# A change to a kernel

A Trainium2 kernel in raw Bass. Each change is traced through the code before it is run; then its result is given, and at the end why.

## The inputs

From the reference program:

~~~python
D_MODEL = 1024
BATCH = 1
SEQ = 256
DEPTH = 1
MIX_WIDTH = D_MODEL
CONV_CH = MIX_WIDTH // 2
RWKV_CH = MIX_WIDTH - CONV_CH
RWKV_HEAD = 64
RWKV_HEADS = RWKV_CH // RWKV_HEAD
CONV_WIDTH = 31
LORA_W = 64
LORA_A = 64
LORA_G = 128
RWKV_PROJ = 3 * RWKV_CH + LORA_W + LORA_A + LORA_G
IN_PROJ = 2 * CONV_CH + RWKV_PROJ
RWKV_SPLITS = [RWKV_CH, 2 * RWKV_CH, 3 * RWKV_CH, 3 * RWKV_CH + LORA_W, 3 * RWKV_CH + LORA_W + LORA_A]
PEER_HEADS = 8
PEER_NKEYS = 128
PEER_EXPERTS = PEER_NKEYS * PEER_NKEYS
PEER_DQ = 256
PEER_TOPK = 16
PEER_CHUNK = 128
RMS_EPS = 1e-6
LN_EPS = 1e-5
GN_EPS = 64e-5
F32 = jnp.float32
HEAD_DIM = 128
DSA_HEADS = 4
MOBA_HEADS = 4
IDX_HEADS = 8
IDX_DIM = 64
DSA_TOPK_MAX = 256
MOBA_BLOCK = 256
MOBA_TOPK = 3
D_FF = -(-8 * D_MODEL // 768) * 256
ROPE_THETA = 10000.0
EPS = 1e-6
NEG = -1e30
DSA_Q_BLOCK = 128
MOBA_Q_BLOCK = 32
DSA_W = DSA_HEADS * HEAD_DIM
MOBA_W = MOBA_HEADS * HEAD_DIM
IN_W = sum(IN_SIZES)
N_MOD = 6
def setup_inputs(seed=0):
    out = dict(first_inputs(seed))
    for name, value in second_inputs(seed + 1).items():
        if name != "x":
            out[name + "_2"] = value
    return out
def setup_inputs(seed=0):
    import zlib
    import numpy as np
    out = dict(_drawn_inputs(seed))
    spreads = {}
    factors = {'norm_mix_g': 4.509,
     'conv_dw_b': 5.268,
     'conv_ln_w': 6.759,
     'conv_ln_b': 6.914,
     'rwkv_w2': 2.905,
     'rwkv_a0': 4.147,
     'rwkv_k_k': 3.416,
     'rwkv_k_a': 3.591,
     'rwkv_gn_w': 7.424,
     'rwkv_gn_b': 7.369,
     'norm_ffn_g': 8.0,
     'g_mix_norm_2': 5.077,
     'g_ffn_norm_2': 4.07,
     'g_q_dsa_2': 8.0,
     'g_k_dsa_2': 8.0,
     'g_q_moba_2': 8.0,
     'g_k_moba_2': 8.0}
    for name, (base, spread) in spreads.items():
        noise = np.random.default_rng([zlib.crc32(name.encode()), seed]).standard_normal(out[name].shape)
        drawn = base * np.exp(spread * noise) if base else spread * noise
        out[name] = __import__('jax').numpy.asarray(drawn.astype(out[name].dtype))
    for name, factor in factors.items():
        out[name] = (out[name] * factor).astype(out[name].dtype)
    return out
~~~

## The kernel

This version passes the check below. Parts that the changes do not touch are left out, as marked.

~~~python
from contextlib import ExitStack
import numpy as np
import concourse.bass as bass
from concourse import mybir
ALU = mybir.AluOpType
ACT = mybir.ActivationFunctionType
F32 = mybir.dt.float32
U32 = mybir.dt.uint32
F32R = mybir.dt.float32r
AX_X = mybir.AxisListType.X
P = 128
D = 1024
KT = D // P
# ... lines 14 to 19 left out
C = 64
NC = T // C
# ... lines 22 to 30 left out
RING = 4
SLOT = KT * 512
# ... lines 33 to 50 left out
SLOTS = {}
# ... lines 52 to 96 left out
def build(nc, xT_in, vecs_in, consts_in, slots_in, experts_in, out):
    with ExitStack() as ctx:
        def sb(name, shape, dt=F32):
            return ctx.enter_context(nc.sbuf_tensor(name, shape, dt))
        def sem(name):
            return ctx.enter_context(nc.semaphore(name))
        psum = [ctx.enter_context(nc.psum_tensor(f"bank{i}", [P, 512], F32)) for i in range(8)]
        ring_at = -(-nc.sbuf_base // 32) * 32
        ring = sb("ring", [P, RING, SLOT])
        xT = sb("xT", [P, KT, T])
        uT = sb("uT", [P, KT, T])
        mixT = sb("mixT", [P, KT, T])
# ... lines 109 to 112 left out
        gain = sb("gain", [P, 4, KT])
        csil = sb("csil", [P, 2, KT, 32])
# ... lines 115 to 119 left out
        ring_r = nc.alloc_sbuf_tensor_at("ring_r", [P, RING, SLOT], F32R, offset=ring_at)
# ... lines 121 to 137 left out
        slot_loaded = [sem(f"slot_loaded{i}") for i in range(RING)]
        slot_used = [sem(f"slot_used{i}") for i in range(RING)]
        def slot(n, width=512, kts=KT, rounded=False):
            return (ring_r if rounded else ring)[:, n % RING, 0:kts * width].rearrange("p (k n) -> p k n", k=kts)
        def wait_slot(eng, n):
            eng.wait_ge(slot_loaded[n % RING], 16 * (n // RING + 1))
        def free_slot(ins, n):
            ins.then_inc(slot_used[n % RING], 1)
        def load_slots(eng, first, last):
            for n in range(first, min(last, NSLOTS)):
                if n >= RING:
                    eng.wait_ge(slot_used[n % RING], n // RING)
                eng.dma_start(ring[:, n % RING, :], slots_in[n]).then_inc(slot_loaded[n % RING], 16)
        def after(name, part=None):
            o, w = SLOTS[name]
            return o + (w if part is None else part) + RING
        def done(eng, ins, s, value):
            ins.then_inc(s, 1)
            eng.wait_ge(s, value)
        class Chain:
            def __init__(self, eng, s):
                self.eng, self.s, self.n = eng, s, 0
            def __call__(self, ins):
                self.n += 1
                done(self.eng, ins, self.s, self.n)
        seq_v, seq_a, seq_g = sem("seq_v"), sem("seq_a"), sem("seq_g")
        chains = {}
        def chain(key, eng, s):
            if key not in chains:
                chains[key] = Chain(eng, s)
            chains[key].eng = eng
            return chains[key]
        GV = [(0, SLOTS[n][0] + i) for n in ("ada", "ada2", "ada3") for i in range(SLOTS[n][1])]
        GV += [(1, SLOTS["mod2"][0] + i) for i in range(12)]
# ... lines 172 to 189 stand in the diff
            pe.wait_ge(gv_out, q + 1)
            for m in range(4):
                col = 4 * q + m
                ins = pe.matmul(psum[7][:, col:col + 1], mrow[:, m * P:(m + 1) * P], ones[:, 0:1],
                                start=True, stop=True)
            ins.then_inc(gv_col, 1)
        def act_mod_row(act, q):
            act.wait_ge(gv_row, q + 1)
# ... lines 198 to 204 stand in the diff
                if q > first:
                    pe_mod_cols(pe, q - 1)
            pe_mod_cols(pe, last - 1)
        c_ready, c_zero, in_ready = sem("c_ready"), sem("c_zero"), sem("in_ready")
        with nc.Block() as block:
            @block.sync
            def _(sp):
                sp.dma_start(vec[:], vecs_in).then_inc(in_ready, 16)
                load_slots(sp, 0, 2)
                sp.dma_start(con[:], consts_in).then_inc(in_ready, 16)
                sp.dma_start(xT[:], xT_in).then_inc(in_ready, 16)
                load_slots(sp, 2, after("ada"))
            @block.scalar
            def _(act):
                act.wait_ge(in_ready, 48)
                act.wait_ge(c_zero, 1)
                act.activation(csil[:, 0, :, 0], vcol("c", 0, 8), ACT.Silu).then_inc(c_ready, 1)
                act.activation(csil[:, 1, :, 0], vcol("c_2", 0, 8), ACT.Silu).then_inc(c_ready, 1)
                for q in range(4):
                    act_mod_row(act, q)
            @block.tensor
            def _(pe):
                pe.wait_ge(c_ready, 2)
                pe_mod(pe, 0, 4)
            @block.vector
            def _(dve):
                v = chain("v", dve, seq_v)
                dve.memset(csil[:], 0.0).then_inc(c_zero, 1)
                for j, e in enumerate((RMS_EPS, LN_EPS, GN_EPS, 1.0)):
                    v(dve.memset(epsc[:, j:j + 1], e))
                dve.wait_ge(in_ready, 48)
                dve.wait_ge(gv_col, 4)
                v(dve.tensor_tensor(mod1[:, 0:16], psum[7][:, 0:16], vcol("ada_b", 0, 16), ALU.add))
                v(dve.scalar_tensor_tensor(gain[:, 0, :], mod1[:, 8:16], 1.0, vcol("norm_mix_g", 0, 8), ALU.add, ALU.mult))
        if STOP == "mod":
            return
        nm_sq, nm_ms, nm_rstd, nm_n, nm_shift = (sem("nm_" + x) for x in ("sq", "ms", "rstd", "n", "shift"))
        shifted = [0]
        norms = [0]
        def inverse_root(act, dst, src, scale, eps, s, value):
            act.activation(dst, src, ACT.Ln, bias=eps, scale=scale).then_inc(s, 1)
            act.wait_ge(s, value)
            return act.activation(dst, dst, ACT.Exp, scale=-0.5)
        def act_squares(act, ready):
            for k in range(KT):
                ready(k)
                act.activation(uT[:, k, :], xT[:, k, :], ACT.Square).then_inc(nm_sq, 1)
        def pe_sum_squares(pe):
            for k in range(KT):
                pe.wait_ge(nm_sq, KT * norms[0] + k + 1)
                ins = pe.matmul(psum[0][:, 0:T], ones, uT[:, k, :], start=(k == 0), stop=(k == KT - 1))
            ins.then_inc(nm_ms, 1)
        class Norm:
# ... lines 258 to 260 left out
            def act(self, act, split):
# ... lines 262 to 265 left out
                for k in range(KT + 2):
                    if k < KT:
                        act.wait_ge(nm_n, KT * self.n + k + 1)
# ... lines 269 to 271 left out
                    if k >= 2 and k % 2:
                        act.wait_ge(nm_shift, shifted[0] - min(k, KT - 1) + k - 2)
# ... lines 274 to 276 left out
            def dve(self, dve, split):
                dve.wait_ge(nm_rstd, 2 * self.n + 2)
                for k in range(KT):
# ... lines 280 to 299 left out
        split_hi, split_lo, split_xhi, split_xlo = (sem("split_" + x) for x in ("hi", "lo", "xhi", "xlo"))
        class Split:
# ... lines 302 to 315 left out
            def weights(self, i, rounded=False):
                n, width, col, _ = self.pieces[i]
                return slot(n, width, self.kts, rounded)[:, :, col:col + P]
            def act_x_pair(self, act, k):
                act.copy(self.xh[:, k:k + 2], self.x[:, k:k + 2]).then_inc(split_xhi, 1)
# ... lines 321 to 328 left out
            def act_hi(self, act, i):
                if i < len(self.pieces):
# ... lines 331 to 333 left out
                    act.copy(self.hi[:, i % self.buffers], self.weights(i)).then_inc(split_hi, 1)
# ... lines 335 to 361 left out
        in_mm, in_ev, in_zero, in_glu = sem("in_mm"), sem("in_ev"), sem("in_zero"), sem("in_glu")
# ... lines 363 to 365 left out
        cv_acc, cv_sq, cv_mm, cv_sd, cv_out = (sem(f"cv_{x}") for x in ("acc", "sq", "mm", "sd", "out"))
        SPLIT = 8
        win = Split([(SLOTS["w_in"][0] + s, 512, col, i) for i, (s, col) in enumerate(w_in_tiles[:SPLIT])],
                    KT, uT, 10496, in_mm)
        with nc.Block() as block:
# ... lines 371 to 378 left out
            def _(pe):
                for i, (s, col) in enumerate(w_in_tiles):
# ... lines 381 to 385 left out
                    else:
# ... lines 387 to 389 left out
                        for k in range(KT):
                            ins = pe.matmul(dst, slot(n)[:, k, col:col + P], uT[:, k, :], start=(k == 0), stop=(k == KT - 1))
# ... lines 392 to 394 left out
                for ct in range(CT):
                    ins = pe.matmul(psum[0][:, 0:T], ones, mixT[:, ct, :], start=(ct == 0), stop=(ct == CT - 1))
# ... lines 397 to 403 left out
            def _(act):
                s0 = SLOTS["w_in"][0]
                mix_norm.act(act, win)
                for i in range(22):
# ... lines 408 to 410 left out
                    if i % 4 == 3 or i == 21:
                        act.sem_inc(slot_used[(s0 + i // 4) % RING], 1)
                    if i < 4:
                        ins = act.copy(ypad[:, i, TAPS - 1:], src)
                    elif i < 8:
                        ins = act.activation(mixT[:, i - 4, :], src, ACT.Sigmoid)
                    else:
                        ins = act.copy(pB[:, i - 8, 1:], src)
                    ins.then_inc(in_ev, 1)
                act.wait_ge(cv_acc, TAPS * CT + CT)
                act.activation(sqc, mixT[:, 0:CT, :], ACT.Square).then_inc(cv_sq, 1)
# ... lines 422 to 424 left out
                act.activation(mixT[:, 0:CT, :], mixT[:, 0:CT, :], ACT.Silu).then_inc(seq_a, 1)
                for q in (4, 5):
                    act_mod_row(act, q)
            @block.vector
            def _(dve):
# ... lines 430 to 434 left out
                for i in range(CT):
                    dve.wait_ge(in_ev, 5 + i)
                    dve.tensor_tensor(ypad[:, i, TAPS - 1:], ypad[:, i, TAPS - 1:], mixT[:, i, :], ALU.mult).then_inc(in_glu, 1)
                for j in range(TAPS):
                    for ct in range(CT):
                        n = j * CT + ct
                        src, wc = ypad[:, ct, j:j + T], vcol("conv_dw_w", n)
                        if j == 0:
                            dve.wait_ge(in_glu, ct + 1)
                            ins = dve.tensor_scalar(mixT[:, ct, :], src, wc, vcol("conv_dw_b", ct), ALU.mult, ALU.add)
                        else:
                            dve.wait_ge(cv_acc, n - CT + 1)
                            ins = dve.scalar_tensor_tensor(mixT[:, ct, :], src, wc, mixT[:, ct, :], ALU.mult, ALU.add)
# ... lines 448 to 451 left out
                for ct in range(CT):
                    dve.tensor_tensor(mixT[:, ct, :], mixT[:, ct, :], mean, ALU.subtract).then_inc(cv_acc, 1)
                dve.tensor_tensor(xs, pB[:, :, 0:T], pB[:, :, 1:T + 1], ALU.subtract)
                dve.wait_ge(cv_sd, 2)
                for ct in range(CT):
                    dve.wait_ge(cv_acc, TAPS * CT + ct + 1)
                    v(dve.scalar_tensor_tensor(mixT[:, ct, :], mixT[:, ct, :], vcol("conv_ln_w", ct), var,
                                               ALU.mult, ALU.mult))
                    dve.tensor_scalar(mixT[:, ct, :], mixT[:, ct, :], vcol("conv_ln_b", ct), None,
                                      ALU.add).then_inc(cv_out, 1)
# ... lines 462 to 464 left out
        BDk, BDb, BDc, BDr, BDv = (area(B0 + i * 2048, CT, NC, 2, C) for i in range(5))
        RH = area(B0 + 10240, CT, NC, 2, C)
        bS = area(B0 + 12288, CT, NC, C)
        gate = area(B0 + 13312, CT, T)
        bv = area(B0 + 14336, CT, T)
        dec = area(B0 + 15360, CT, NC, C + 1)
        T0 = area(B0 + 16400, CT, T)
        T1 = area(B0 + 17424, CT, T)
        T2, T3, T4 = uT[:, 0:4, :], uT[:, 4:8, :], mixT[:, 4:8, :]
# ... lines 474 to 476 left out
        def by_chunk(a):
            return a.rearrange("p c (n t) -> p c n t", n=NC)
        rw = {x: sem("rw_" + x) for x in ("zero", "xs", "th", "sg", "lora", "sigw", "a", "g", "ld", "L", "D", "sq",
                                          "ss", "nrm", "kap", "bs", "ks", "rs", "rk", "bonus", "gout", "ssmax")}
        with nc.Block() as block:
# ... lines 482 to 496 left out
            def _(dve):
                v = chain("v", dve, seq_v)
                for i in (12, 13, *range(12)):
                    dve.scalar_tensor_tensor(xs[:, i, :], xs[:, i, :], vcol("rwkv_mu", i), pB[:, i, 1:T + 1],
                                             ALU.mult, ALU.add).then_inc(rw["xs"], 1)
# ... lines 502 to 509 left out
                for ct in range(CT):
                    dve.tensor_tensor_scan(T3[:, ct, :], cst("chunk"), T2[:, ct, :], 0.0, ALU.mult,
                                           ALU.add).then_inc(rw["L"], 1)
                dve.wait_ge(rw["a"], CT)
                dve.wait_ge(rw["L"], CT)
                for ct in range(CT):
                    v(dve.tensor_scalar(T0[:, ct, :], T1[:, ct, :], -1.0, vcol("rwkv_k_a", ct), ALU.add, ALU.mult))
                v(dve.scalar_tensor_tensor(T0, T0, 1.0, k, ALU.add, ALU.mult))
# ... lines 518 to 524 left out
                dve.sem_inc(rw["ssmax"], 1)
# ... lines 526 to 543 left out
            def _(act):
# ... lines 545 to 554 left out
                for h in range(2):
                    act.wait_ge(rw["g"], h + 1)
                    act.copy(gate[:, 2 * h:2 * h + 2, :], psum[4 - 4 * h][:, :].rearrange("p (c t) -> p c t", c=2)
                             ).then_inc(rw["gout"], 1)
                act_mod_row(act, 6)
# ... lines 560 to 562 left out
                act.activation(bv, bv, ACT.Exp, scale=-0.5).then_inc(rw["nrm"], 1)
                act.wait_ge(rw["zero"], 1)
                for sign in (1, -1):
                    for ct in range(CT):
# ... lines 567 to 569 left out
                        act.activation(dec[:, ct, :, 1:] if sign > 0 else by_chunk(T3)[:, ct], by_chunk(T3)[:, ct],
                                       ACT.Exp, scale=float(sign)).then_inc(rw["D"], 1)
                act_mod_row(act, 7)
                act_mod_row(act, 8)
# ... lines 574 to 576 left out
                for hh in range(2):
                    s = slice(64 * hh, 64 * hh + 64)
                    act.copy(BDc[s, :, :, hh, :], RH[s, :, :, 0, :])
                    act.copy(BDr[s, :, :, hh, :], RH[s, :, :, 1, :])
                    act.copy(BDb[s, :, :, hh, :], bS[s])
                for q in (9, 10, 11):
                    act_mod_row(act, q)
            @block.tensor
            def _(pe):
                n = SLOTS["lora"][0]
                wait_slot(pe, n)
                lora = ring[:, n % RING, :]
# ... lines 589 to 605 left out
                pe_mod_row(pe, 6)
                pe.wait_ge(rw["g"], 2)
                pe.sem_inc(slot_used[n % RING], 1)
# ... lines 609 to 615 left out
                pe_mod_cols(pe, 6)
                pe_mod_row(pe, 7)
# ... lines 618 to 622 left out
                    if ct % 2:
                        ins.then_inc(rw["bonus"], 1)
                pe_mod_cols(pe, 7)
                pe_mod(pe, 8, 12)
        if STOP == "prep":
            return
        def bdm(at):
            return area(at, CT, P)
        names = ["Po", "Q", "QT", "N", "RB", "RK", "tb", "tk"]
        mat = {n: bdm(i * 512) for i, n in enumerate(names)}
        RP, WM = ([area(4608 + (2 * j + i) * 1024, CT, 2, P) for j in range(2)] for i in range(2))
        Ss = area(4096, CT, C)
        Vs = area(4352, CT, C)
        Us = area(8704, CT, C)
        Rn = area(B0 + 18448, CT, C)
        st = area(B0 + 18704, 3, NC, CT)
        yT = T0
        Ybd = uT[:, :, :].rearrange("p a (d x) -> p (a d) x", d=2).rearrange("p (c e) x -> p c e x", c=NC)
        yn = area(B0 + 17424, NC, CT, C)
        sq = area(512, NC, CT, C)
        rc_mm, rc_ev, rc_zero, rc_half, rc_sum, rc_var, rc_sd = (sem(f"rc_{x}") for x in ("mm", "ev", "zero", "half", "sum", "var", "sd"))
        def two(bank, n=P):
            return psum[bank][:, 0:2 * n].rearrange("p (c x) -> p c x", c=2)
        class Steps:
            (G1, G3, G2, TV, P2, M2, TB, TK, L1R, L1W, L2R, L2W, L3R, L3W, RN, Q_, QT_, Z_, Q2T, Y_, U_, S_,
             Y) = range(23)
            COUNT = 2 * 23
        S = Steps
        NEEDS = {S.P2: S.G3, S.M2: S.G3, S.L1R: S.M2, S.L1W: S.M2, S.L2R: S.L1W, S.L2W: S.L1W, S.L3R: S.L2W,
# ... lines 652 to 657 stand in the diff
                g = chain("g", pool, seq_g)
                for n in names:
                    if n not in ("tb", "tk"):
                        g(pool.memset(mat[n][0:64, :, C:P], 0.0))
                        g(pool.memset(mat[n][64:128, :, 0:C], 0.0))
                for a in (RP[0][:, :, 0, :], WM[0][:, :, 0, :], RP[1][:, :, 1, :], WM[1][:, :, 1, :]):
                    g(pool.memset(a[0:64, :, C:P], 0.0))
# ... lines 665 to 682 stand in the diff
                        n = base + 2 * k + h
                        need = max(n - 5, base + 2 * NEEDS[k] + h + 1 if k in NEEDS else 0, 0)
                        if need > 0:
                            pe.wait_ge(rc_ev, need)
                        return n % 6
                    def products(k, terms, n=P):
                        for h in HALVES:
                            b = begin(k, h)
                            for j in range(2):
                                for i, (l, r_) in enumerate(terms):
                                    ins = pe.matmul(psum[b][:, j * n:(j + 1) * n], l(2 * h + j), r_(2 * h + j),
                                                    start=(i == 0), stop=(i == len(terms) - 1))
                            ins.then_inc(rc_mm, 1)
                    def flip(k, src):
                        for h in HALVES:
                            b = begin(k, h)
                            for j in range(2):
                                ins = pe.transpose(psum[b][:, j * P:(j + 1) * P], src(2 * h + j), ident)
                            ins.then_inc(rc_mm, 1)
                    def both(a):
                        return lambda ct: a[:, ct].rearrange("p a x -> p (a x)")
                    def part(a, i):
                        return lambda ct: a[:, ct, i, :]
                    def bd(a):
                        return lambda ct: a[:, ct, c].rearrange("p h t -> p (h t)")
                    def m(name):
                        return lambda ct: mat[name][:, ct, :]
                    def rh(lo, hi):
                        return lambda ct: RH[:, ct, c, lo:hi, :].rearrange("p a t -> p (a t)")
                    products(S.G1, [(bd(BDb), rh(0, 2))])
                    products(S.G3, [(bd(BDc), lambda ct: bS[:, ct, c, :])], C)
                    products(S.G2, [(bd(BDk), rh(0, 2))])
# ... lines 715 to 725 stand in the diff
                    products(S.Q_, [(part(WM[1], 0), m("Po"))])
                    products(S.QT_, [(m("Po"), part(WM[1], 0))])
                    products(S.Z_, [(m("QT"), part(RP[1], 0))])
                    products(S.Q2T, [(m("Q"), m("QT"))])
                    products(S.Y_, [(m("Po"), part(RP[0], 0))])
                    products(S.U_, [(part(RP[1], 0), lambda ct: Rn[:, ct, :])], C)
# ... lines 732 to 754 stand in the diff
                v = chain("v", dve, seq_v)
                dve.wait_ge(gv_col, 12)
                dve.tensor_tensor(mod1[:, 16:48], psum[7][:, 16:48], vcol("ada_b", 16, 32),
                                  ALU.add).then_inc(mod1_read, 1)
                dve.wait_ge(mod1_read, 1)
                v(dve.scalar_tensor_tensor(gain[:, 1, :], mod1[:, 32:40], 1.0, vcol("norm_ffn_g", 0, 8), ALU.add, ALU.mult))
                dve.wait_ge(rc_zero, 1)
                halves = [0]
                H = (slice(0, 64), slice(64, 128))
                for c in range(NC):
                    base = c * S.COUNT
                    def begin(k, h):
                        dve.wait_ge(rc_mm, base + 2 * k + h + 1)
                        return (base + 2 * k + h) % 6
                    def tiles(h):
                        return slice(2 * h, 2 * h + 2)
                    def masked(dst, bank, h, head, mask, width=P, off=0):
                        s = H[head]
                        return dve.tensor_tensor(dst[s, tiles(h), head * C:head * C + C], two(bank, width)[s, :, off:off + C],
                                                 cst(mask)[s].unsqueeze(1).to_broadcast([64, 2, C]), ALU.mult)
                    def last(ins):
                        ins.then_inc(rc_ev, 1)
                    def copy(k, dst):
                        for h in HALVES:
                            last(dve.tensor_copy(dst[:, tiles(h)], two(begin(k, h))))
                    def combine(k, dst, a, op):
                        for h in HALVES:
                            last(dve.tensor_tensor(dst[:, tiles(h)], a[:, tiles(h)], two(begin(k, h)), op))
                    def first_power(k, pw, sm, mask, width):
                        for h in HALVES:
# ... lines 785 to 812 left out
                    copy(S.P2, RP[0][:, :, 1, :])
                    copy(S.M2, WM[0][:, :, 1, :])
                    copy(S.TB, mat["tb"])
                    copy(S.TK, mat["tk"])
                    for k, a, old in ((S.L1R, RP, 0), (S.L1W, WM, 0), (S.L2R, RP, 1), (S.L2W, WM, 1)):
                        for h in HALVES:
                            b = psum[begin(k, h)][:, :].rearrange("p (c a x) -> p c a x", c=2, a=2)
                            dve.tensor_copy(a[1 - old][:, tiles(h), 1, :], b[:, :, 1, :])
                            last(dve.tensor_tensor(a[1 - old][:, tiles(h), 0, :], a[old][:, tiles(h), 0, :],
                                                   b[:, :, 0, :], ALU.add))
                    combine(S.L3R, RP[1][:, :, 0, :], RP[0][:, :, 0, :], ALU.add)
                    combine(S.L3W, WM[1][:, :, 0, :], WM[0][:, :, 0, :], ALU.add)
                    for h in HALVES:
                        last(dve.tensor_scalar(Rn[:, tiles(h)], two(begin(S.RN, h), C), -1.0, None, ALU.mult))
                    copy(S.Q_, mat["Q"])
                    copy(S.QT_, mat["QT"])
                    combine(S.Z_, RP[0][:, :, 0, :], RP[1][:, :, 0, :], ALU.subtract)
                    copy(S.Q2T, mat["Po"])
                    combine(S.Y_, RP[1][:, :, 0, :], RP[0][:, :, 0, :], ALU.add)
# ... lines 832 to 835 left out
                    for h in HALVES:
                        dve.tensor_tensor(Ss[:, tiles(h)], Ss[:, tiles(h)], two(banks[h], C), ALU.add).then_inc(rc_sum, 1)
                    for h in HALVES:
                        dve.wait_ge(rc_sum, 2 * c + h + 1)
                        last(dve.tensor_tensor(Ss[:, tiles(h)], Ss[:, tiles(h)],
                                               dec[:, tiles(h), c, C:C + 1].to_broadcast([P, 2, C]), ALU.mult))
                    for h in HALVES:
                        last(dve.tensor_copy(yn[:, c, tiles(h)], two(ybanks[h], C)))
                dve.wait_ge(rc_ev, NC * S.COUNT)
                bc = [P, NC * CT, C]
                flat = lambda a: a.rearrange("p n c i -> p (n c) i")
                mu, vr, sd = (st[:, i].rearrange("p n c -> p (n c)") for i in range(3))
                v(dve.tensor_reduce(mu, flat(yn), AX_X, ALU.add))
                v(dve.tensor_scalar(mu, mu, 1.0 / C, None, ALU.mult))
                v(dve.tensor_tensor(flat(yn), flat(yn), mu.unsqueeze(2).to_broadcast(bc), ALU.subtract))
                v(dve.tensor_tensor(flat(sq), flat(yn), flat(yn), ALU.mult))
                v(dve.tensor_reduce(vr, flat(sq), AX_X, ALU.add))
                v(dve.tensor_scalar(vr, vr, 1.0 / C, GN_EPS, ALU.mult, ALU.add))
                dve.reciprocal(vr, vr).then_inc(rc_var, 1)
                dve.wait_ge(rc_sd, 1)
                for c in range(NC):
                    for h in range(2):
                        ins = dve.tensor_tensor(Ybd[H[h], c, :, h * C:h * C + C], yn[H[h], c],
                                                st[H[h], 2, c].unsqueeze(2).to_broadcast([64, CT, C]), ALU.mult)
                    last(ins)
                for c in range(NC):
                    dve.wait_ge(rc_mm, NC * S.COUNT + c + 1)
                    y = psum[c][:, :].rearrange("p (c x) -> p c x", c=CT)
                    for h in range(2):
                        ins = dve.tensor_copy(yT[H[h], :, c * C:c * C + C], y[H[h], :, h * C:h * C + C])
                    last(ins)
                dve.wait_ge(rc_ev, NC * (S.COUNT + 2))
                for ct in range(CT):
# ... lines 869 to 888 stand in the diff
                           squares=True):
            mm, ev = sem(tag + "_mm"), sem(tag + "_ev")
            s0 = SLOTS[name][0]
            sp3 = Split([(s0 + s, width, col, i) for i, (s, col) in enumerate(tiles)], kts, rhs, at, mm, buffers,
                        x_split)
            with nc.Block() as block:
                @block.sync
                def _(sp):
                    load_slots(sp, *load)
                @block.tensor
                def _(pe):
                    for i in range(len(tiles)):
                        sp3.pe_products(pe, i, psum[i][:, 0:T], wait_x=not x_split).then_inc(mm, 1)
                    if squares:
                        pe_sum_squares(pe)
                @block.scalar
                def _(act):
                    sp3.act_hi(act, 0)
                    if not x_split:
                        sp3.act_x(act)
                    for i in range(1, LEAD):
                        sp3.act_hi(act, i)
                    for i in range(len(tiles)):
                        sp3.act_hi(act, i + LEAD)
                        if squares:
                            act.wait_ge(ev, i + 1)
                            act.activation(uT[:, i, :], xT[:, i, :], ACT.Square).then_inc(nm_sq, 1)
                @block.vector
                def _(dve):
# ... lines 918 to 922 left out
                    for i, (s, _) in enumerate(tiles):
                        sp3.dve_lo(dve, i + LEAD)
                        dve.wait_ge(mm, i + 1)
                        dve.scalar_tensor_tensor(xT[:, i, :], psum[i][:, 0:T], gates[:, i:i + 1], xT[:, i, :],
                                                 ALU.mult, ALU.add).then_inc(ev, 1)
                        if i == len(tiles) - 1 or tiles[i + 1][0] != s:
                            dve.sem_inc(slot_used[(s0 + s) % RING], 1)
        eight = [(i // 4, (i % 4) * P) for i in range(8)]
        residual_block("o1", "w_out", eight, mixT, mod1[:, 16:24], (after("mod2"), after("w_out")), 0)
# ... lines 932 to 947 left out
        keys = mixT[:, :, :].rearrange("p a (b k) -> p (a b) k", k=NKEYS)
# ... lines 949 to 962 left out
        wq_mm, wq_ev, ut_mm, ut_ev = sem("wq_mm"), sem("wq_ev"), sem("ut_mm"), sem("ut_ev")
        keys_loaded = sem("keys_loaded")
        sc_mm, sc_used, tk_ready, tk_best, tk_exp, tk_expert = (
            sem(x) for x in ("sc_mm", "sc_used", "tk_ready", "tk_best", "tk_exp", "tk_expert"))
        row_loaded = [sem(f"row_loaded{j}") for j in range(GRING)]
        rows_used, dotted, gelued, diag_ready = (sem(x) for x in ("rows_used", "dotted", "gelued", "diag_ready"))
        px_ev, px_mm, px_out = sem("px_ev"), sem("px_mm"), sem("px_out")
        wq = Split([(SLOTS["w_q"][0] + i // 4, 512, (i % 4) * P, i) for i in range(NHP)], KT, uT, 2048, wq_mm,
                   buffers=4)
        def q_tile(i):
            return slot(SLOTS["w_q"][0] + i // 4)[:, 0:TT, (i % 4) * P:(i % 4 + 1) * P]
# ... lines 974 to 977 left out
        with nc.Block() as block:
            @block.sync
            def _(sp):
                sp.dma_start(mixT[:, :, :].rearrange("p a t -> p (a t)"), slots_in[KEYS_AT][:, 0:NHP * NKEYS]
# ... lines 982 to 1044 left out
            def _(act):
# ... lines 1046 to 1049 left out
                for i in range(NHP):
                    wq.act_hi(act, i + LEAD)
                    act.wait_ge(wq_mm, i + 1)
                    act.copy(q_tile(i), psum[4 + i % 2][:, 0:T].rearrange("p (a b) -> p a b", a=TT)).then_inc(wq_ev, 1)
                    if i == 1:
                        for n in range(2 * TT):
                            act.wait_ge(ut_mm, n + 1)
                            act.copy(utok[:, n // 2, 512 * (n % 2):512 * (n % 2) + 512], psum[n][:, :]).then_inc(ut_ev, 1)
# ... lines 1058 to 1068 left out
            def _(dve):
# ... lines 1070 to 1086 left out
                def key_top(h):
                    dve.wait_ge(sc_mm, h + 1)
                    if h % 2:
                        dve.sem_inc(slot_used[(SLOTS["w_q"][0] + h // 2) % RING], 1)
                    top16(lambda j: psum[6 + h % 2][:, j * NKEYS:(j + 1) * NKEYS], lambda j: work[:, j, :],
                          lambda j: top[:, j // 2, j % 2, :], lambda j: topu[:, j // 2, j % 2, :], 2 * TT)
                    dve.sem_inc(sc_used, 1)
                    v(dve.tensor_copy(topi, topu))
                    v(dve.tensor_tensor(cand.rearrange("p t (a b) -> p t a b", a=TOPK),
                                        top[:, :, 0, :].unsqueeze(3).to_broadcast(bc),
                                        top[:, :, 1, :].unsqueeze(2).to_broadcast(bc), ALU.add))
# ... lines 1098 to 1102 left out
                def decode(h, half):
# ... lines 1104 to 1109 left out
                    v(dve.tensor_reduce(pick[:, half], hot, AX_X, ALU.add))
                def experts(h):
                    v(dve.scalar_tensor_tensor(pick[:, 0], pick[:, 0], float(NKEYS), pick[:, 1], ALU.mult, ALU.add))
                    dve.tensor_copy(picked(expert, h), pick[:, 0]).then_inc(tk_expert, 1)
                def gates(h):
                    dve.wait_ge(tk_exp, h + 1)
                    v(dve.tensor_reduce(den[:, :, 0], picked(prob, h), AX_X, ALU.add))
# ... lines 1117 to 1141 left out
                for h in range(HEADS):
                    for tt in range(TT):
                        for k in range(TOPK):
                            r = row_of(h, tt, k)
                            dve.wait_ge(row_loaded[r % GRING], 16 * (r // GRING + 1))
                            dve.tensor_tensor_reduce(rows[:, r % GRING, 0:D], rows[:, r % GRING, 0:D], utok[:, tt, :],
                                                     1.0, 0.0, ALU.mult, ALU.add, hdot[:, r:r + 1]).then_inc(dotted, 1)
# ... lines 1149 to 1165 left out
        with nc.Block() as block:
            @block.scalar
            def _(act):
                for tt in range(TT):
                    for h in range(2):
                        act.copy(ptok[:, tt, 512 * h:512 * h + 512], psum[2 * tt + h][:, :]).then_inc(px_ev, 1)
# ... lines 1172 to 1184 left out
            def _(dve):
                for k in range(KT):
                    dve.wait_ge(px_mm, k // 2 + 1)
                    dve.scalar_tensor_tensor(xT[:, k, :], psum[4 + k // 2][:, (k % 2) * T:(k % 2 + 1) * T],
                                             mod1[:, 40 + k:41 + k], xT[:, k, :], ALU.mult, ALU.add).then_inc(px_out, 1)
        if STOP == "peer":
            return
        with nc.Block() as block:
            @block.scalar
            def _(act):
# ... lines 1195 to 1197 left out
                act_squares(act, lambda k: act.wait_ge(nm_n, KT * norms[0] + k + 1))
            @block.vector
            def _(dve):
                dve.wait_ge(nm_rstd, 2 * norms[0] + 2)
                for k in range(KT):
# ... lines 1203 to 1212 left out
        sgate = area(7424, 2 * KT, T)
# ... lines 1214 to 1216 left out
        def item(kind, s, col, dst, func=ACT.Copy, scale=1.0):
            return kind, s, col, dst, func, scale
# ... lines 1219 to 1223 left out
        items += [item("weight", 4, tt, wi[:, tt, :], scale=IDX_SCALE) for tt in range(TT)]
# ... lines 1225 to 1228 left out
        i2_mm, i2_ev = sem("i2_mm"), sem("i2_ev")
        i2_feat = [n for n, it in enumerate(items) if it[0] == "feat"]
        wi2 = Split([(SLOTS["w_in2"][0] + items[n][1], 512, items[n][2], n) for n in i2_feat], KT, uT, 11552, i2_mm)
        with nc.Block() as block:
# ... lines 1233 to 1236 left out
            def _(pe):
                s0 = SLOTS["w_in2"][0]
                for n, (kind, s, col, *_) in enumerate(items):
# ... lines 1240 to 1243 left out
                    bank, w = psum[n % 8], slot(s0 + s)
# ... lines 1245 to 1247 left out
                    for half in range(2 if kind == "key" else 1):
                        for k in range(KT):
                            if kind == "key":
                                o, l, r = bank[64 * half:64 * half + 64, 0:T], w[:, k, 0:64], uT[:, k, :]
                            elif kind == "token":
# ... lines 1253 to 1255 left out
                            ins = pe.matmul(o, l, r, start=(k == 0), stop=(k == KT - 1))
                    ins.then_inc(i2_mm, 1)
            @block.scalar
            def _(act):
                s0 = SLOTS["w_in2"][0]
                mix2_norm.act(act, wi2)
                for n, (kind, s, col, dst, func, scale) in enumerate(items):
# ... lines 1263 to 1265 left out
                    if n == len(items) - 1 or items[n + 1][1] != s:
                        act.sem_inc(slot_used[(s0 + s) % RING], 1)
                    width = {"feat": T, "key": T, "token": CH, "weight": HEADS}[kind]
                    act.activation(dst, psum[n % 8][:, 0:width], func, scale=scale).then_inc(i2_ev, 1)
# ... lines 1270 to 1276 left out
        rope = slot(SLOTS["rope"][0], P, 32).rearrange("p k n -> p (k n)")
# ... lines 1278 to 1283 left out
        hr = {x: sem("hr_" + x) for x in ("sq", "mm", "iev", "sev", "rec", "nrm", "cs", "rev", "fin")}
        gains2 = ("g_q_dsa_2", "g_k_dsa_2", "g_q_moba_2", "g_k_moba_2")
        gt_mm, gt_ev = sem("gt_mm"), sem("gt_ev")
        def pe_gate(pe, n):
# ... lines 1288 to 1290 left out
            for k in range(KT):
                ins = pe.matmul(psum[4 + n % 4][:, 0:T], slot(SLOTS["gates"][0] + n // 4)[:, k, (n % 4) * P:(n % 4 + 1) * P],
                                uT[:, k, :], start=(k == 0), stop=(k == KT - 1))
            ins.then_inc(gt_mm, 1)
        def act_gates(act, first, last):
            for n in range(first, last):
                act.wait_ge(gt_mm, n + 1)
                if n % 4 == 3:
                    act.sem_inc(slot_used[(SLOTS["gates"][0] + n // 4) % RING], 1)
                act.activation(sgate[:, 8 + n, :], psum[4 + n % 4][:, 0:T], ACT.Sigmoid).then_inc(gt_ev, 1)
        with nc.Block() as block:
            @block.tensor
            def _(pe):
                wait_slot(pe, SLOTS["rope"][0])
                for g in range(GROUPS):
# ... lines 1306 to 1308 left out
                    elif 7 <= g < 15:
                        pe.wait_ge(hr["sev"], g - 6)
                    elif g >= 15:
# ... lines 1312 to 1316 left out
                    for j in range(2):
# ... lines 1318 to 1321 left out
                        elif g < 11:
# ... lines 1323 to 1330 left out
            def _(act):
                for i in range(4):
                    act.activation(rs[:, 4 * i:4 * i + 4, :], qk[:, 4 * i:4 * i + 4, :], ACT.Square).then_inc(hr["sq"], 1)
                for g in range(3, 11):
                    act.wait_ge(hr["mm"], g + 1)
                    act.activation(rs[:, 2 * g - 6:2 * g - 4, :], psum[g % 4][:, :].rearrange("p (j t) -> p j t", j=2),
                                   ACT.Ln, bias=epsc[:, 0:1], scale=1.0 / HD).then_inc(hr["sev"], 1)
                for i in range(8):
                    act.wait_ge(hr["sev"], i + 1)
                    act.activation(rs[:, 2 * i:2 * i + 2, :], rs[:, 2 * i:2 * i + 2, :], ACT.Exp,
                                   scale=-0.5).then_inc(hr["rec"], 1)
                act_gates(act, 0, 4)
            @block.vector
            def _(dve):
                wait_slot(dve, SLOTS["rope"][0])
                v = chain("v", dve, seq_v)
                def rotate(g, x, n, which, base):
# ... lines 1348 to 1351 left out
                    v(dve.tensor_tensor(t, ps, sin[which].unsqueeze(1).to_broadcast(s), ALU.mult))
                    dve.sem_inc(hr[base], 1)
                    v(dve.tensor_tensor(x, x, cos[which].unsqueeze(1).to_broadcast(s), ALU.mult))
                    dve.tensor_tensor(x, x, t, ALU.add).then_inc(hr["fin"], 1)
# ... lines 1356 to 1372 left out
        ix_mm, ix_relu, ix_acc, ix_top = sem("ix_mm"), sem("ix_relu"), sem("ix_acc"), sem("ix_top")
        width = [P * (tt + 1) for tt in range(TT)]
        with nc.Block() as block:
# ... lines 1376 to 1397 left out
            def _(dve):
                for n in range(TT * HEADS):
# ... lines 1400 to 1405 left out
                    dve.scalar_tensor_tensor(dst, relu[:, n % 4, 0:width[tt]], wi[:, tt, h:h + 1], prev,
                                             ALU.mult, ALU.add).then_inc(ix_acc, 1)
# ... lines 1408 to 1424 left out
                for tt in range(TT):
                    w = slice(0, width[tt])
                    v(dve.tensor_scalar(maskd[:, tt, w], left[:, tt, w], TAKEN / 2, NEG, ALU.is_gt, ALU.mult))
                    v(dve.tensor_tensor(maskd[:, tt, w], maskd[:, tt, w], causal[:, tt, w], ALU.add))
# ... lines 1429 to 1434 left out
        at = {x: sem("at_" + x) for x in ("s", "sm", "max", "exp", "rec", "p", "t", "pT", "o", "oT")}
# ... lines 1436 to 1438 left out
        with nc.Block() as block:
# ... lines 1440 to 1476 left out
            def _(dve):
                for n in range(NI + 1):
                    if n < NI:
# ... lines 1480 to 1484 left out
                        dve.scalar_tensor_tensor(sm[:, n % 4, 0:w], psum[n % 4][:, 0:w], HD ** -0.5, mask,
                                                 ALU.mult, ALU.add).then_inc(at["sm"], 1)
# ... lines 1487 to 1496 left out
                dve.sem_inc(slot_used[SLOTS["rope"][0] % RING], 1)
            @block.scalar
            def _(act):
                for n in range(NI + 3):
# ... lines 1501 to 1505 left out
                    if 2 <= n < NI + 2:
# ... lines 1507 to 1510 left out
                        act.copy(pT[:, m % 2, 0:w], psum[4 + m % 2][:, 0:w]).then_inc(at["pT"], 1)
                    if n >= 3:
                        b, h, tt, w = what(n - 3)
                        act.wait_ge(at["o"], n - 2)
                        act.copy(mixT[:, 4 * b + h, tt * P:(tt + 1) * P], psum[6 + (n - 3) % 2][:, 0:P]).then_inc(at["oT"], 1)
        if STOP == "attn":
            return
        merged = area(15648, KT, T)
        gated = area(17696, 4, T)
        br_mm, br_ev, br_t = sem("br_mm"), sem("br_ev"), sem("br_t")
        wbr = Split([(SLOTS["w_br"][0] + n // 8, D, (n % 8) * P, n) for n in range(16)], 4, mixT, 19840, br_mm)
        with nc.Block() as block:
# ... lines 1523 to 1537 left out
            def _(dve):
                s0 = SLOTS["w_br"][0]
                wbr.dve_start(dve)
                for n in range(16):
# ... lines 1542 to 1544 left out
                    if m == 7:
                        dve.sem_inc(slot_used[(s0 + b) % RING], 1)
# ... lines 1547 to 1550 left out
                    if b:
                        dve.wait_ge(br_ev, n + 1)
                        dve.tensor_tensor(merged[:, m, :], merged[:, m, :], dst, ALU.add).then_inc(br_t, 1)
# ... lines 1554 to 1558 left out
        gu_mm, gu_act, gu_ev = sem("gu_mm"), sem("gu_act"), sem("gu_ev")
        NGU = SLOTS["w_gu"][1]
        wgu = Split([(SLOTS["w_gu"][0] + n // 4, 512, (n % 4) * P, n) for n in range(4 * NGU)], KT, uT, 5632, gu_mm)
        ffh, ffl = area(15872, FT, T, rounded=True), area(21504, FT, T, rounded=True)
        ff_hi = sem("ff_hi")
        with nc.Block() as block:
# ... lines 1565 to 1578 left out
            def _(act):
                ffn2_norm.act(act, wgu)
                for m in range(4 * NGU):
# ... lines 1582 to 1586 left out
                    elif s:
                        n = 2 * (s - 1) + j - 2
                        act.wait_ge(gu_ev, n + 1)
                        act.copy(ffh[:, n, :], ff[:, n, :]).then_inc(ff_hi, 1)
                for n in (FT - 2, FT - 1):
                    act.wait_ge(gu_ev, n + 1)
                    act.copy(ffh[:, n, :], ff[:, n, :]).then_inc(ff_hi, 1)
            @block.vector
            def _(dve):
                ffn2_norm.dve(dve, wgu)
                for m in range(4 * NGU):
                    s, j = m // 4, m % 4
                    wgu.dve_lo(dve, m + LEAD)
                    if j >= 2:
# ... lines 1601 to 1604 left out
                        if j == 3:
                            dve.sem_inc(slot_used[(SLOTS["w_gu"][0] + s) % RING], 1)
                    elif s >= 2:
# ... lines 1608 to 1615 left out
        out_done = sem("out_done")
# ... lines 1617 to 1622 left out
def kernel(**inputs):
# ... lines 1624 to 1670 left out
    xT = np.ascontiguousarray(w["x"][0].T.reshape(KT, P, T).transpose(1, 0, 2))
# ... lines 1672 to 1675 left out
    out = nc.dram_tensor("out_dram", (P, KT, T), F32, kind="ExternalOutput").ap()
# ... lines 1677 to 1680 left out
~~~

## The check

Each version is built for the chip and then run in the instruction-level simulator with its race detector on. The run must end, and the outputs must be finite and agree with the reference within bounds. A version can fail by a data race, a semaphore race, a deadlock, NaN or inf, wrong values, a read of memory that it has not written, or a refusal by the build. The simulator fills memory that was never written with NaN and refuses most reads of bytes that still belong to an earlier tile.

## Change 1, to the kernel above

~~~diff
--- before.py
+++ after.py
@@ -172,18 +172,14 @@
         gv_row, gv_out, gv_col = sem("gv_row"), sem("gv_out"), sem("gv_col")
         mod1_read = sem("mod1_read")
         mrow = area(ARENA - 512, 512)
-        def row_bank(q):
-            return 6 if 12 <= q < 18 else 5 + q % 2
         def pe_mod_row(pe, q):
             which, n = GV[q]
             wait_slot(pe, n)
-            if 13 <= q < 18:
-                pe.wait_ge(gv_out, q)
-            elif q >= 2:
+            if q >= 2:
                 pe.wait_ge(gv_out, q - 1)
             for k in range(KT):
                 g = 32 * (k % 4)
-                ins = pe.matmul(psum[row_bank(q)][g:g + 32, :], csil[:, which, k, :], slot(n)[:, k, :],
+                ins = pe.matmul(psum[5 + q % 2][g:g + 32, :], csil[:, which, k, :], slot(n)[:, k, :],
                                 start=(k < 4), stop=(k >= 4))
             ins.then_inc(gv_row, 1)
         def pe_mod_cols(pe, q):
@@ -198,7 +194,7 @@
             act.sem_inc(slot_used[GV[q][1] % RING], 1)
             if q:
                 act.wait_ge(gv_col, q)
-            act.copy(mrow, psum[row_bank(q)][:, :]).then_inc(gv_out, 1)
+            act.copy(mrow, psum[5 + q % 2][:, :]).then_inc(gv_out, 1)
         def pe_mod(pe, first, last):
             for q in range(first, last):
                 pe_mod_row(pe, q)
@@ -652,6 +648,8 @@
                  S.L3W: S.L2W, S.Q_: S.L3W, S.QT_: S.L3W, S.Z_: S.QT_, S.Q2T: S.QT_, S.Y_: S.Q2T, S.RN: S.TV,
                  S.U_: S.Y_, S.S_: S.U_, S.Y: S.U_}
         HALVES = (0, 1)
+        gs_prod, gs_sum = sem("gs_prod"), sem("gs_sum")
+        gs_buf = mixT[:, 4:8, :].rearrange("p (b c) t -> p b (c t)", b=2)
         with nc.Block() as block:
             @block.gpsimd
             def _(pool):
@@ -665,18 +663,22 @@
                     g(pool.memset(a[64:128, :, 0:C], 0.0))
                 g(pool.memset(Ybd, 0.0))
                 pool.memset(Ss, 0.0).then_inc(rc_zero, 1)
+                for j in range(12):
+                    for k in range(1, KT):
+                        a = 7 * j + k - 1
+                        pool.wait_ge(gs_prod, KT * j + k + 1)
+                        if a:
+                            pool.wait_ge(gs_sum, a)
+                        pool.tensor_tensor(mrow, mrow, gs_buf[:, a % 2, :], ALU.add).then_inc(gs_sum, 1)
+                    pool.wait_ge(gs_sum, 7 * (j + 1))
+                    pool.sem_inc(gv_out, 1)
             @block.sync
             def _(sp):
                 load_slots(sp, after("ada3"), after("mod2"))
             @block.tensor
             def _(pe):
-                pe_mod_row(pe, 12)
+                pe.wait_ge(rc_zero, 1)
                 pe.wait_ge(mod1_read, 1)
-                pe_mod_row(pe, 13)
-                pe_mod_cols(pe, 12)
-                pe_mod_row(pe, 14)
-                pe_mod_cols(pe, 13)
-                pe.wait_ge(rc_zero, 1)
                 for c in range(NC):
                     base = c * S.COUNT
                     def begin(k, h):
@@ -715,11 +717,14 @@
                     flip(S.TV, bd(BDv))
                     products(S.P2, [(part(WM[1], 1), part(RP[1], 1))])
                     products(S.M2, [(part(RP[1], 1), part(WM[1], 1))])
+                    if c:
+                        pe_mod_cols(pe, 11 + 3 * c)
                     flip(S.TB, bd(BDb))
                     flip(S.TK, bd(BDk))
                     for old, (k, kw) in enumerate(((S.L1R, S.L1W), (S.L2R, S.L2W))):
                         products(k, [(part(WM[old], 1), both(RP[old]))], 2 * P)
                         products(kw, [(part(RP[old], 1), both(WM[old]))], 2 * P)
+                    pe_mod_cols(pe, 12 + 3 * c)
                     products(S.L3R, [(part(WM[0], 1), part(RP[0], 0))])
                     products(S.L3W, [(part(RP[0], 1), part(WM[0], 0))])
                     products(S.RN, [(bd(BDc), lambda ct: Ss[:, ct, :]), (m("N"), lambda ct: Vs[:, ct, :])], C)
@@ -732,23 +737,13 @@
                     products(S.S_, [(m("tb"), lambda ct: Us[:, ct, :]), (m("tk"), lambda ct: Vs[:, ct, :])], C)
                     products(S.Y, [(bd(BDr), lambda ct: Ss[:, ct, :]), (m("RB"), lambda ct: Us[:, ct, :]),
                                    (m("RK"), lambda ct: Vs[:, ct, :])], C)
-                    pe_mod_cols(pe, 14 + c)
-                    if c < NC - 1:
-                        pe_mod_row(pe, 15 + c)
+                    pe_mod_cols(pe, 13 + 3 * c)
                 pe.wait_ge(rc_ev, NC * S.COUNT)
-                pe_mod_row(pe, 18)
-                pe_mod_row(pe, 19)
-                pe_mod_cols(pe, 18)
-                pe_mod_row(pe, 20)
                 for c in range(NC):
                     pe.wait_ge(rc_ev, NC * S.COUNT + c + 1)
                     for ct in range(CT):
                         ins = pe.transpose(psum[c][:, ct * P:(ct + 1) * P], Ybd[:, c, ct, :], ident)
                     ins.then_inc(rc_mm, 1)
-                for q in (21, 22, 23):
-                    pe_mod_cols(pe, q - 2)
-                    pe_mod_row(pe, q)
-                pe_mod_cols(pe, 22)
                 pe_mod_cols(pe, 23)
             @block.vector
             def _(dve):
@@ -869,20 +864,29 @@
                     v(dve.tensor_scalar(yT[:, ct, :], yT[:, ct, :], vcol("rwkv_gn_w", ct), vcol("rwkv_gn_b", ct),
                                         ALU.mult, ALU.add))
                 v(dve.tensor_tensor(yT, yT, bv, ALU.add))
+                dve.wait_ge(gv_col, 24)
                 v(dve.tensor_tensor(mixT[:, 4:8, :], yT, gate, ALU.mult))
-                dve.wait_ge(gv_col, 24)
                 v(dve.tensor_tensor(mod2[:, 0:48], psum[7][:, 48:96], vcol("b_mod_2", 0, 48),
                                   ALU.add))
                 v(dve.scalar_tensor_tensor(gain[:, 2, :], mod2[:, 8:16], 1.0, vcol("g_mix_norm_2", 0, 8), ALU.add, ALU.mult))
                 v(dve.scalar_tensor_tensor(gain[:, 3, :], mod2[:, 32:40], 1.0, vcol("g_ffn_norm_2", 0, 8), ALU.add, ALU.mult))
             @block.scalar
             def _(act):
-                for q in range(12, 19):
-                    act_mod_row(act, q)
+                for j in range(12):
+                    n = GV[12 + j][1]
+                    wait_slot(act, n)
+                    for k in range(KT):
+                        a = 7 * j + k - 1
+                        if k == 0:
+                            act.wait_ge(gv_col, 12 + j)
+                        elif a >= 2:
+                            act.wait_ge(gs_sum, a - 1)
+                        act.activation(mrow if k == 0 else gs_buf[:, a % 2, :], slot(n)[:, k, :], ACT.Copy,
+                                       scale=csil[:, 1, k, 0:1]).then_inc(gs_prod, 1)
+                    act.wait_ge(gs_prod, KT * (j + 1))
+                    act.sem_inc(slot_used[n % RING], 1)
                 act.wait_ge(rc_var, 1)
                 act.activation(st[:, 2], st[:, 1], ACT.Sqrt).then_inc(rc_sd, 1)
-                for q in range(19, 24):
-                    act_mod_row(act, q)
         if STOP == "rwkv":
             return
         def residual_block(tag, name, tiles, rhs, gates, load, at, width=512, kts=KT, buffers=6, x_split=None,
~~~

### Trace

1. The diff, in order.
 - Hunks 1 and 2: `row_bank` goes. `pe_mod_row` and `act_mod_row` use `psum[5 + q % 2]`, and `pe_mod_row` uses the wait `gv_out >= q - 1`.
 - Hunk 3: adds semaphores `gs_prod` and `gs_sum`, and `gs_buf`, a view of `mixT[:, 4:8, :]` as two buffers of 512.
 - Hunk 4: Pool gets a loop adding `gs_buf` into `mrow` and raising `gv_out`. The PE loses rows 12 to 14 and cols 12 and 13 before the recurrence.
 - Hunk 5: adds `pe_mod_cols` inside the recurrence, at `11 + 3*c` and `12 + 3*c`.
 - Hunk 6: adds `13 + 3*c` and removes the later rows and cols; cols 23 stays.
 - Hunk 7: DVE's `gv_col >= 24` moves before the write of `mixT[:, 4:8, :]`. ACT's row copies become scaled copies from the ring.

2. Arithmetic. The old row put four groups of 32 PSUM rows into `mrow`, and cols summed them over partitions with `ones[:, 0:1]`; only column 0 of each csil group of 32 is nonzero. Now `mrow[p, x]` is the sum over k of `slot[p, k, x] * csil[p, 1, k, 0]`, and cols still sums over partitions. Both give the sum over p and k. `GV[12 + j]` is `(1, mod2 slot j)`, so index 1 of csil is right. The product remains the same quantity.

3. Column coverage. `NC = 256 / 64 = 4`. c=0 issues 12 and 13 (no first call); c=1 issues 14, 15, 16; c=2 issues 17, 18, 19; c=3 issues 20, 21, 22; the end issues 23. Each q from 12 to 23 appears once, in order, filling columns 48 to 95 of bank 7. DVE reads `psum[7][:, 48:96]`. Complete.

4. `gv_out` and `gv_col` values. Earlier blocks leave both at 12. Pool's `sem_inc(gv_out, 1)` makes it 13 + j, and cols(12 + j) waits for `q + 1 = 13 + j`. Cols(12 + j) raises `gv_col` to 13 + j. Could another increment meet these waits? ACT no longer raises `gv_out` in this block, and the PE alone raises `gv_col`. The producers are single.

5. `mrow` between engines. ACT at k=0 waits `gv_col >= 12 + j`: for j=0 that is cols(11), for j=11 cols(22), each the last reader of the previous row. Pool at k=1 waits `gs_prod >= 8j + 2`, which counts the k=0 copy and the k=1 product. At j=5, k=1 the value is 42 and a is 35; Pool also waits `gs_sum >= 35`, its own last add. After the seventh add it waits `gs_sum >= 7(j+1)` and only then raises `gv_out`. Consecutive Pool adds are thus fenced by completions, as the Trainium skill's GPSIMD page wants. The PE reads after that increment. No unordered pair on `mrow`.

6. Does ACT overwrite a `gs_buf` half that Pool still reads? The product for a writes half `a % 2`; its last reader is add a-2, whose completion makes `gs_sum` a-1, and ACT waits `gs_sum >= a - 1` for a >= 2. For a=0 and a=1 the halves are fresh. At j=1, k=1, a=7 and the wait is 6, covering add 5. At j=11, k=7, a=83 and the wait is 82. Pool's matching wait is `8*11 + 8 = 96`, the count of the last product. Closed.

7. Other users of `mixT[:, 4:8, :]`. T4 is the same memory, named in the previous block's setup; the block boundary separates it. The printed recurrence reads BD*, RH, bS, dec, mat, RP, WM, Ss, Vs, Us, Rn, yT (T0), Ybd (uT), yn (T1 space), st, sq, bv and gate, not T4. Some recurrence lines are left out, and nothing printed makes T4 live here. The one printed write is DVE's final product, now after `gv_col >= 24`; cols(23) follows the last Pool add. Conv output sits in tiles 0:4, untouched. The moved wait does exactly what is needed.

8. Operands. `gs_buf[:, i, :]` is [128, 512], since two rows of 256 merge contiguously; `slot(n)[:, k, :]` is [128, 512]; `mrow` is 512 wide. The scale `csil[:, 1, k, 0:1]` is [128, 1], written by Silu in the first block. The ScalarE page allows scale as a per-partition pointer operand. Could Copy refuse one? The tables page says id 128 and its neighbours get special operand handling without saying more; Copy with an immediate scale is used elsewhere in the kernel. Nothing printed refuses it. Pool touches SBUF only, fp32 throughout.

9. Ring slots. ACT does `wait_slot`, eight reads, `wait_ge(gs_prod, 8(j+1))`, then one `slot_used` increment. The old `act_mod_row` gave one increment per row too. The wait proves the reads finished, so a reload cannot overtake them. Counts remain, and `load_slots` is unchanged.

10. PSUM. Rows now exist only for q below 12, for which the old `row_bank` gave the same `5 + q % 2` and the same wait. Recurrence banks are `n % 6`, 0 to 5; cols write bank 7. DVE reads bank 7 columns 16:48 and raises `mod1_read`, which the PE waits for before any cols. The final DVE read waits for 24. With `start=True` the written-bits are cleared but data stays, and each column is a single matmul. No conflict.

11. Deadlock. Could the PE stalled at cols(12) block its supplier? ACT j=0 needs `gv_col` 12 and a loaded slot, Pool needs `gs_prod`; neither needs the recurrence. Pool reaches its loop after the memsets and `rc_zero`. Row j needs cols(11 + j), earlier in PE order each time. At the end DVE's `rc_sd` comes from ACT after j=11, whose gate is `gv_col >= 23`, cols(22) in c=3; ACT does not need cols(23). The transposes wait on DVE, and cols(23) comes after them with `gv_out` 24 already reachable. DVE waits for 24 only after it has evacuated the transposes. SP's loads past mod2 need only ACT's frees. No cycle.

12. Weighing. Every new buffer has its ordering wait and every count matches. The riskiest new access is ACT's reuse of the `gs_buf` halves, which `act.wait_ge(gs_sum, a - 1)` closes; next is the pointer scale on Copy, a small builder risk. The forecast is that the version passes.

Verdict before the run: it passes the check (chance of passing: 87 in 100).

### Result

The version passed the check. It also gave the right result on a Trainium2 chip.

## Why change 1 passed

A near version deadlocked:

~~~text
DeadlockException: Deadlock detected!
simulate(): machine quiescent with 60 timeline(s) still parked — deadlock:
  core 0 I-1707: parked on SemWait { wait: SyncWait { sync_type: semaphore, id: 165, ant_name: Some("gs_prod"), wait_mode: sem_ge_imm, wait_value: Some(74), wait_reg: None }, receive_overhead_ns: 8 }
  core 0 I-1796: parked on SemWait { wait: SyncWait { sync_type: semaphore, id: 104, ant_name: Some("slot_used0"), wait_mode: sem_ge_imm, wait_value: Some(8), wait_reg: None }, receive_overhead_ns: 0 }
[cut]
~~~

From that version to this one:

~~~diff
--- before.py
+++ after.py
@@ -651,5 +651,4 @@
         gs_prod, gs_sum = sem("gs_prod"), sem("gs_sum")
         gs_buf = mixT[:, 4:8, :].rearrange("p (b c) t -> p b (c t)", b=2)
-        SCAN_COLS = ((12, 13), (14, 15, 16), (17, 18, 19), (20, 21, 22, 23))
         with nc.Block() as block:
             @block.gpsimd
@@ -719,4 +718,6 @@
                     products(S.P2, [(part(WM[1], 1), part(RP[1], 1))])
                     products(S.M2, [(part(RP[1], 1), part(WM[1], 1))])
+                    if c:
+                        pe_mod_cols(pe, 11 + 3 * c)
                     flip(S.TB, bd(BDb))
                     flip(S.TK, bd(BDk))
@@ -724,4 +725,5 @@
                         products(k, [(part(WM[old], 1), both(RP[old]))], 2 * P)
                         products(kw, [(part(RP[old], 1), both(WM[old]))], 2 * P)
+                    pe_mod_cols(pe, 12 + 3 * c)
                     products(S.L3R, [(part(WM[0], 1), part(RP[0], 0))])
                     products(S.L3W, [(part(RP[0], 1), part(WM[0], 0))])
@@ -736,7 +738,5 @@
                     products(S.Y, [(bd(BDr), lambda ct: Ss[:, ct, :]), (m("RB"), lambda ct: Us[:, ct, :]),
                                    (m("RK"), lambda ct: Vs[:, ct, :])], C)
-                    if c < NC - 1:
-                        for q in SCAN_COLS[c]:
-                            pe_mod_cols(pe, q)
+                    pe_mod_cols(pe, 13 + 3 * c)
                 pe.wait_ge(rc_ev, NC * S.COUNT)
                 for c in range(NC):
@@ -745,6 +745,5 @@
                         ins = pe.transpose(psum[c][:, ct * P:(ct + 1) * P], Ybd[:, c, ct, :], ident)
                     ins.then_inc(rc_mm, 1)
-                for q in SCAN_COLS[NC - 1]:
-                    pe_mod_cols(pe, q)
+                pe_mod_cols(pe, 23)
             @block.vector
             def _(dve):
~~~

The place most easily broken is the order between the PE's columns and the ACT queue. ACT's row `j` starts with `act.wait_ge(gv_col, 12 + j)`, so row 11 needs `gv_col` 23, raised by `pe_mod_cols(pe, 22)`. Only after row 11 does ACT issue the `ACT.Sqrt` that raises `rc_sd`. DVE waits for `rc_sd` before writing `Ybd`, and the PE waits on `rc_ev` for `Ybd` before each transpose. Columns up to 22 must therefore precede the transposes. `pe_mod_cols(pe, 13 + 3 * c)` gives 22 at c=3, inside the recurrence; only 23 remains after the transposes, and ACT does not wait for it.

The near version left 20 to 23 behind the transposes. Column 19 raises `gv_col` to 20, while row `j`=9 needs 21. ACT has then issued 72 products (9 rows of 8), and Pool waits for product 2 of row 9, `8*9 + 2` = 74: the printed `gs_prod` wait. Likely ACT was parked on `gv_col` 21 and PE on `rc_ev`; those lines are cut. The parked `slot_used0` wait is likely a load behind a slot that ACT had not freed.

The rule, from the code: no wait in a queue may depend on an instruction behind it in a ring of queues. The same lap would also stop a chip; not run there for the near version.

The trace in hindsight. The forecast was right. Step 11 decided it: it walked `rc_sd`, `cols(22)` in c=3 and `cols(23)` after the transposes, the same path that the near version closed into a cycle, there from `cols(20)` on. Steps 5 and 6 recount correctly: 42 and 35 at `j`=5, 82 and 96 at the end. Step 5 leans on the GPSIMD page too far: the page asks for that wait where a Pool instruction reads partitions that a different core wrote, while these adds all cover the same partitions.

Step 8 has false words: "id 128 and its neighbours". The page names ids 4, 128 and 129. Its open doubt, a pointer scale on `ACT.Copy`, is settled, since the build accepted it and the chip gave the right result.

Step 7 rested partly on left-out recurrence lines for T4 being unused there, and said so; the result agrees.

To carry over. When a producer moves to an engine whose queue also holds a later signal, list which consumer instructions that signal must follow, and check that every one it waits for is issued ahead of the consumer's wait on the signal's result.
